# A change to a kernel

A Trainium2 kernel in raw Bass. Each change is traced through the code before it is run; then its result is given, and at the end why.

## The inputs

From the reference program:

~~~python
D_MODEL = 1024
BATCH = 1
SEQ = 512
DEPTH = 1
CHUNK = 64
Q_BLOCK = 128
POOL_WIDTH = D_MODEL // 2
POOL_WINDOWS = (2, 4, 8, 16)
N_POOL_GROUPS = len(POOL_WINDOWS)
POOL_GROUP = POOL_WIDTH // N_POOL_GROUPS
SB_HEAD_DIM = 64
SB_HEADS = (D_MODEL // 2) // SB_HEAD_DIM
SB_WIDTH = SB_HEADS * SB_HEAD_DIM
IN_WIDTH = POOL_WIDTH + 3 * SB_WIDTH
N_BRANCHES = 2
D_FF = 4 * D_MODEL
RMS_EPS = 1e-6
DEPTH_2 = 2
N_META = 16
N_A_LAYERS = DEPTH_2 // 2
N_B_LAYERS = DEPTH_2 - N_A_LAYERS
NORM_EPS = 1e-6
GDN_QK_HEADS = 8
GDN_V_HEADS = 16
GDN_DK = 128
GDN_DV = 128
GDN_CONV = 4
GDN_CHUNK = 64
GDN_QK_W = GDN_QK_HEADS * GDN_DK
GDN_V_W = GDN_V_HEADS * GDN_DV
GDN_CONV_W = 2 * GDN_QK_W + GDN_V_W
GDN_IN_W = GDN_CONV_W + GDN_V_W + 2 * GDN_V_HEADS
MLA_HEADS = 16
MLA_NOPE = 128
MLA_ROPE = 64
MLA_V = 128
MLA_Q_RANK = 256
MLA_KV_RANK = 128
MLA_QK = MLA_NOPE + MLA_ROPE
MLA_V_W = MLA_HEADS * MLA_V
MLA_IN_W = MLA_Q_RANK + MLA_V_W
ROPE_THETA = 10000.0
def setup_inputs(seed=0):
    out = dict(first_inputs(seed))
    for name, value in second_inputs(seed + 1).items():
        if name != "x":
            out[name + "_2"] = value
    return out
def setup_inputs(seed=0):
    import zlib
    import numpy as np
    out = dict(_drawn_inputs(seed))
    spreads = {}
    factors = {'pool_scale': 3.732,
     'b_gate': 8.0,
     'g_post_mix': 3.021,
     'g_pre_mlp': 3.278,
     'g_post_mlp': 3.426,
     'pre_norm_2': 2.696,
     'post_norm_2': 3.822,
     'gdn_out_norm_2': 5.064,
     'kv_norm_2': 5.725,
     'kv_latent_norm_2': 5.904,
     'mla_q_latent_norm_2': 8.0}
    for name, (base, spread) in spreads.items():
        noise = np.random.default_rng([zlib.crc32(name.encode()), seed]).standard_normal(out[name].shape)
        drawn = base * np.exp(spread * noise) if base else spread * noise
        out[name] = __import__('jax').numpy.asarray(drawn.astype(out[name].dtype))
    for name, factor in factors.items():
        out[name] = (out[name] * factor).astype(out[name].dtype)
    return out
~~~

## The kernel

This version passes the check below. Parts that the changes do not touch are left out, as marked.

~~~python
import concourse.bass as bass
import numpy as np
from concourse import mybir
from contextlib import ExitStack
F32 = mybir.dt.float32
FR = mybir.dt.float32r
BF16 = mybir.dt.bfloat16
ALU = mybir.AluOpType
ACT = mybir.ActivationFunctionType
AX = mybir.AxisListType
P = 128
D = 1024
KT = D // P
SEQ, META = 512, 16
T = META + SEQ
# ... lines 16 to 18 left out
AHEAD = 2
NG = 4
HG = 4
CHUNKS = 5
LATER = CHUNKS - 1
BIG = 1.0e18
P_U = 0
P_PAIR = P_U + 4
P_GATE = P_PAIR + 16
P_BR = P_GATE + 12
P_OUT = P_BR + 8
# ... lines 30 to 55 left out
def build(nc, A, out):
    ctx = ExitStack()
    with ctx:
# ... lines 59 to 62 left out
        X = sb("x_res", KT * T)[:].rearrange("p (k t) -> p k t", k=KT)
# ... lines 64 to 76 left out
        HS = sb("h_split", 2 * KT * T, FR)[:].rearrange("p (h k t) -> p h k t", h=2, k=KT)
# ... lines 78 to 82 left out
        F = sb("work", 9408)
        with nc.sbuf_tensor("y_split", [P, 2 * KT * T], FR) as yt:
            Y = yt[:].rearrange("p (h k t) -> p h k t", h=2, k=KT)
        OV = sb("ov", 2 * KT * T)
# ... lines 87 to 92 left out
        PS = ctx.enter_context(nc.psum_tensor("ps", [P, 8, 512], F32))
# ... lines 94 to 98 left out
        N1 = norm_scratch(F, 6208, SEQ)
        N2 = norm_scratch(OV, 0, T)
        N2r = norm_scratch(OV, 0, SEQ)
# ... lines 102 to 117 left out
        mixf = F[:, 0:4096].rearrange("p (k t) -> p k t", k=KT)
        acc1 = F[:, 0:4096].rearrange("p (k t) -> p k t", k=KT)
# ... lines 120 to 123 left out
        accT = F[:, 0:KT * T].rearrange("p (k t) -> p k t", k=KT)
        QKV = F[:, KT * T:2 * KT * T].rearrange("p (k t) -> p k t", k=KT)
# ... lines 126 to 144 left out
        zrow = (OV[:, 3584:3584 + T], qs_f[:, 0:T], F[:, 8448:8448 + T], AX2[:, 2560:2560 + T])
# ... lines 146 to 163 left out
        def sem(name):
            if name not in sems:
                sems[name] = ctx.enter_context(nc.semaphore(name))
            return sems[name]
        landed = [sem(f"landed{i}") for i in range(RING)]
        hi_ready = sem("hi_ready")
        lo_ready = sem("lo_ready")
        used = sem("panel_used")
        def mat(i, n=P):
            return mats[0:n, i, 0:n]
        def col(name, i=0, n=P):
            return cols[0:n, COL[name] + i:COL[name] + i + 1]
        def turn(p, i, length):
            return p if i is None else p + i * length
        def split_high(act, p, i=None, length=0):
            s = p % RING
            rounds = 16 * (p // RING + 1)
            act.wait_ge(landed[s], rounds if i is None else rounds + i * (16 * length // RING))
            if p >= RING:
                act.wait_ge(used, turn(p - RING + 1, i, length))
            act.activation(wsp[:, s, 0, :], raw[:, s, :], ACT.Copy).then_inc(hi_ready, 1)
        def split_low(pool, p, i=None, length=0):
            s = p % RING
            pool.wait_ge(hi_ready, turn(p + 1, i, length))
            pool.tensor_tensor(wsp[:, s, 1, :], raw[:, s, :], wsp[:, s, 0, :].bitcast(F32),
                               ALU.subtract).then_inc(lo_ready, 1)
        def mm3(pe, o, wh, wl, xh, xl, start, stop):
            pe.matmul(o, wh, xh, start=start, stop=False)
            pe.matmul(o, wh, xl, start=False, stop=False)
            return pe.matmul(o, wl, xh, start=False, stop=stop)
# ... lines 194 to 198 left out
        def panel(p, kt):
            s = p % RING
            c = slice(kt * P, (kt + 1) * P)
            return wsp[:, s, 0, c], wsp[:, s, 1, c]
        def tile_512(pe, p, b, x, i=None, length=0, x_ready=None, signal=True):
            pe.wait_ge(lo_ready, turn(p + 1, i, length))
            for kt in range(KT):
                if x_ready is not None:
                    pe.wait_ge(*split_ready(x_ready, kt + 1))
                last = mm3(pe, PS[:, b, :], *panel(p, kt), x[:, 0, kt, META:T], x[:, 1, kt, META:T],
                           kt == 0, kt == KT - 1)
            last.then_inc(used, 1)
        def tile_T(pe, p, b, x, i=None, length=0, x_ready=None):
            pe.wait_ge(lo_ready, turn(p + 1, i, length))
            for kt in range(KT):
                if x_ready is not None:
                    pe.wait_ge(*split_ready(x_ready, kt + 1))
                last = mm3t(pe, b, *panel(p, kt), x, kt, kt == 0, kt == KT - 1)
            last.then_inc(used, 1)
        NORMS = ["n1", "nA", "n2", "nB", "n3", "nC", "n4", "nD"]
        SPLITS = ["n1", "n2", "n3", "n4", "n5"]
        ADDS = ["nA", "nB", "nC", "nD"]
        ON_PE = ["n2", "n3", "n4"]
        ON_DVE = ["n1", "nA", "nB", "nC", "nD"]
        def nth(tag, k, per=KT, among=NORMS):
            return per * among.index(tag) + k
        def split_ready(tag, k):
            return sem("norm_lo"), nth(tag, k, among=SPLITS)
        def added(tag, k):
            return sem("norm_added_pool" if k % 2 else "norm_added"), nth(tag, k // 2 + 1, KT // 2, among=ADDS)
        def squares_read(tag, k):
# ... lines 230 to 249 stand in the diff
                    pe.wait_ge(sem("norm_sq"), nth(tag, kt + 1))
                    for a in range(2 if wide else 1):
                        w = HALF if wide else SEQ
                        last = pe.matmul(PS[:, b + a, 0:w], mat(m), N["sq"][kt % 2][:, a * w:(a + 1) * w],
# ... lines 254 to 256 left out
            pe.wait_ge(*squares_read(tag, KT - 1))
            if wide:
                pe.matmul(PS[:, b, 0:HALF], mat(m), N["sum"][:, 0:HALF], start=True, stop=True)
                last = pe.matmul(PS[:, b + 1, 0:HALF], mat(m), N["sum"][:, HALF:T], start=True, stop=True)
# ... lines 261 to 263 left out
        def norm_rsqrt(act, tag, N, wide, b=4):
            if tag in ON_PE:
                act.wait_ge(*squares_read(tag, KT - 1))
            else:
                act.wait_ge(sem("norm_mean"), nth(tag, 1, 1, among=ON_DVE))
            src = acc2(b) if wide else PS[:, b, :]
            dst = two(N["rs"]) if wide else N["rs"]
            act.activation(dst, src, ACT.Ln, bias=col("eps")).then_inc(sem("norm_ln"), 1)
            act.wait_ge(sem("norm_ln"), nth(tag, 1, 1))
            act.activation(N["rs"], N["rs"], ACT.Exp, scale=-0.5).then_inc(sem("norm_rs"), 1)
        def norm_apply(dve, tag, src, gain, N, lo_at, need=None):
            dve.wait_ge(sem("norm_rs"), nth(need or tag, 1, 1))
            for kt in range(KT + 1):
                if kt < KT:
                    if kt >= 2:
                        dve.wait_ge(*split_ready(tag, kt - 1))
# ... lines 280 to 282 left out
                if kt:
                    dve.wait_ge(sem("norm_hi"), nth(tag, kt, among=SPLITS))
# ... lines 285 to 287 left out
        def norm_high(act, tag, N, at):
            for kt in range(KT):
                act.wait_ge(sem("norm_scaled"), nth(tag, kt + 1, among=SPLITS))
                act.activation(at(0, kt), N["tmp"][kt % 2], ACT.Copy).then_inc(sem("norm_hi"), 1)
        def norm_add(dve, tag, src, gain, N, c):
            dve.wait_ge(sem("norm_rs"), nth(tag, 1, 1))
            for kt in range(KT):
# ... lines 295 to 299 left out
                if kt % 2 == 0:
                    dve.wait_ge(sem("norm_branch"), nth(tag, kt + 1, among=ADDS))
# ... lines 302 to 304 left out
        def norm_add_odd(pool, tag, N, c):
            for kt in range(1, KT, 2):
                pool.wait_ge(sem("norm_branch"), nth(tag, kt + 1, among=ADDS))
                pool.tensor_tensor(X[:, kt, c], X[:, kt, c], N["tmp"][1], ALU.add)\
                    .then_inc(sem("norm_added_pool"), 1)
        REAL, ALL = slice(META, T), slice(0, T)
# ... lines 311 to 331 left out
                return ap.rearrange("p (q two b) -> p q two b", two=2, b=2 ** l)[:, :, odd, :]
            return ap.rearrange("p h (q two b) -> p h q two b", two=2, b=2 ** l)[:, :, :, odd, :]
        def gst(i, n, k):
            return i * n + k
# ... lines 336 to 342 stand in the diff
                sp.dma_start(raw[:, p, :], A["w"][p]).then_inc(landed[p], 16)
            sp.dma_start(wp_raw, A["w_pool"]).then_inc(sem("small_in"), 16)
            sp.dma_start(wba_raw, A["w_ba"]).then_inc(sem("small_in"), 16)
            sp.dma_start(X[:, :, 0:META], A["meta"]).then_inc(sem("late_in"), 16)
            sp.dma_start(conv_w[:, :], A["conv"]).then_inc(sem("late_in"), 16)
            sp.dma_start(rows_ab[:, :], A["rows"]).then_inc(sem("late_in"), 16)
            sp.dma_start(rope, A["rope"]).then_inc(sem("late_in"), 16)
            rounds = STREAM // RING
            with sp.Fori(0, rounds - 1) as i:
                for s in range(RING):
                    sp.wait_ge(lo_ready, i * RING + s + 1)
                    sp.dma_start(raw[:, s, :], A["w"][bass.ds(i * RING + RING + s, 1)]
                                 .rearrange("a p n -> p (a n)")).then_inc(landed[s], 16)
            for p in range(rounds * RING, STREAM):
                sp.wait_ge(lo_ready, p - RING + 1)
                sp.dma_start(raw[:, p % RING, :], A["w"][p]).then_inc(landed[p % RING], 16)
            for k in range(KT):
                sp.wait_ge(*added("nD", k))
                sp.dma_start(out[:, k, :], X[:, k, META:T]).then_inc(sem("stored"), 16)
            sp.wait_ge(sem("stored"), 16 * KT)
        @block.gpsimd
        def _(pool):
# ... lines 365 to 376 left out
            with pool.Fori(0, NG) as g:
                for j in range(8):
                    split_low(pool, P_GDN + AHEAD + j, g, 16)
                for c in range(CHUNKS):
# ... lines 381 to 389 left out
                    pool.tensor_tensor(C0[c % 2][0:n, :, 0:n], m,
                                       mats[0:n, LEVEL, 0:n].unsqueeze(1).to_broadcast([n, HG, n]),
                                       ALU.mult).then_inc(sem("g_c0"), 1)
                for s, (l, c) in enumerate(STEPS):
# ... lines 394 to 398 left out
                    pool.tensor_tensor(CL[s % 2][0:n, :, 0:n], M[c][0:n, :, 0:n],
                                       mats[0:n, LEVEL + l, 0:n].unsqueeze(1).to_broadcast([n, HG, n]),
                                       ALU.mult).then_inc(sem("g_cl"), 1)
                for j in range(8, 16):
                    split_low(pool, P_GDN + AHEAD + j, g, 16)
            norm_add_odd(pool, "nC", N2, ALL)
            pool.memset(F[:, 0:KT * T], 0.0).then_inc(sem("acc_zero"), 1)
            for p in range(P_KV + AHEAD, P_MLA + AHEAD):
                split_low(pool, p)
            with pool.Fori(0, NG) as g:
                for j in range(12):
                    split_low(pool, P_MLA + AHEAD + j, g, 12)
            norm_add_odd(pool, "nD", N2r, REAL)
# ... lines 412 to 425 stand in the diff
            act.activation(wp_s[:, 0, :], wp_raw, ACT.Copy).then_inc(sem("wp_hi"), 1)
            act.activation(wba_s[:, 0, :, :], wba_raw.rearrange("p (k n) -> p k n", k=KT), ACT.Copy)\
               .then_inc(sem("wp_hi"), 1)
            act.activation(wba_all[:, 512:608], mats[:, ONES, 0:96], ACT.Copy).then_inc(sem("wp_hi"), 1)
            norm_rsqrt(act, "n1", N1, False)
            norm_high(act, "n1", N1, hs(REAL))
            for g in range(4):
                split_high(act, P_U + g + AHEAD)
                act.wait_ge(used, P_U + g + 1)
                if g:
                    act.wait_ge(sem("pool_lo"), g)
                act.activation(pa[:, PADC:], PS[:, g % 2, :], ACT.Copy).then_inc(sem("proj_ev"), 1)
# ... lines 438 to 442 left out
                act.activation(Y[:, 0, g, REAL], pool_r, ACT.Copy).then_inc(sem("pool_y"), 1)
            with act.Fori(0, 4) as i:
                for j, dst in enumerate((qf, kf, vf)):
                    split_high(act, P_PAIR + AHEAD + j, i, 4)
                    act.wait_ge(used, turn(P_PAIR + j + 1, i, 4))
                    if j == 0:
                        act.wait_ge(sem("pool_y_lo"), 4)
                    act.activation(dst, PS[:, j, :], ACT.Copy, scale=0.125 if j == 0 else 1.0)\
                       .then_inc(sem("proj_ev"), 1)
                split_high(act, P_PAIR + AHEAD + 3, i, 4)
                for j in range(2):
# ... lines 454 to 470 left out
                    if j == 0:
                        act.wait_ge(used, turn(P_PAIR + 4, i, 4))
# ... lines 473 to 483 left out
            with act.Fori(0, 3) as i:
                for j in range(4):
                    b = j % 2
                    split_high(act, P_GATE + AHEAD + j, i, 4)
                    act.wait_ge(used, turn(P_GATE + j + 1, i, 4))
                    act.activation(ge[b], PS[:, b, :], ACT.Exp, scale=-1.0, bias=negb[:, bass.ds(4 + 4 * i + j, 1)])\
                       .then_inc(sem("sig_exp"), 1)
                    sigmoid(act, gst(i, 4, 4 + j + 1), ge[b],
                            gates[:, bass.ds(4 + 4 * i + j, 1), :].rearrange("p a t -> p (a t)"))
            with act.Fori(0, 2) as i:
                for j in range(4):
                    split_high(act, P_BR + AHEAD + j, i, 4)
# ... lines 496 to 510 stand in the diff
                    split_high(act, P_FF + AHEAD + m, r, 16)
                    act.wait_ge(used, turn(P_FF + m + 1, r, 16))
                    if m >= 2:
                        act.wait_ge(sem("ff_sq"), gst(r, 8, m - 1))
                    act.activation(relu[b], PS[:, m % 4, :], ACT.Relu).then_inc(sem("ff_relu"), 1)
                    act.wait_ge(sem("ff_relu"), c)
# ... lines 517 to 523 stand in the diff
            norm_rsqrt(act, "n3", N2, True)
            norm_high(act, "n3", N2, hs(ALL))
            act.wait_ge(sem("ba_rows"), 1)
            act.activation(two(ba_f[0:32, :]), PS[0:32, 6:8, 0:HALF], ACT.Copy).then_inc(sem("ba_copy"), 1)
# ... lines 528 to 545 left out
            with act.Fori(0, NG) as g:
                def lnexp(t):
                    sigmoid(act, nth_conv(g, t), ee[t % 2], ee[t % 2])
                def l2_square(t):
# ... lines 550 to 552 left out
                    act.activation(l2s[t % 2], QKV[:, t, :], ACT.Square).then_inc(sem("l2_sq"), 1)
# ... lines 554 to 562 left out
                for t in range(8):
                    split_high(act, P_GDN + AHEAD + t, g, 16)
                    act.wait_ge(used, turn(P_GDN + t + 1, g, 16))
# ... lines 566 to 587 left out
                def decays(c):
# ... lines 589 to 597 left out
                    act.wait_ge(sem("g_eabs"), gst(g, CHUNKS * HG, (c + 1) * HG))
# ... lines 599 to 619 left out
                def norm_o(c):
# ... lines 621 to 623 left out
                    if c:
                        act.wait_ge(sem("g_store"), at - 1)
                    act.activation(RO[:, :, 0:n], bank(2, n), ACT.Ln, bias=col("eps")).then_inc(sem("g_oln"), 1)
# ... lines 627 to 629 left out
                def exp_z(t):
                    act.wait_ge(sem("z_copy"), gst(g, 4, t + 1))
                    if t:
                        act.wait_ge(sem("z_silu"), gst(g, 4, t))
                    act.activation(zsig, zrow[t], ACT.Exp, scale=-1.0).then_inc(sem("sig_exp"), 1)
# ... lines 635 to 640 stand in the diff
                    n = tokens(c)[1]
                    at = gst(g, CHUNKS, c + 1)
                    if c < 4:
                        split_high(act, P_GDN + AHEAD + 8 + c, g, 16)
                    if c:
                        act.wait_ge(sem("g_gr2"), gst(g, LATER, c))
# ... lines 647 to 658 left out
                    act.activation(SQO[:, :, 0:n], bank(4, n), ACT.Square).then_inc(sem("g_sqo"), 1)
                    if c != 3:
                        sigmoid_z(min(c, 3))
                norm_o(CHUNKS - 1)
                split_high(act, P_GDN + AHEAD + 12, g, 16)
                for t in range(4):
# ... lines 665 to 671 stand in the diff
            split_high(act, P_KV + AHEAD)
            norm_high(act, "n4", N2, hs(ALL))
            act.wait_ge(used, P_KV + 1)
            act.activation(two(N2["sq"][0]), acc2(0), ACT.Square).then_inc(sem("lat_act"), 1)
            act.wait_ge(sem("lat_pe"), 1)
            act.activation(two(rt[0]), acc2(6), ACT.Ln, bias=col("eps")).then_inc(sem("lat_act"), 1)
# ... lines 678 to 683 left out
            act.wait_ge(used, P_KV + 3)
            norm_high(act, "n5", N2, hs(ALL))
            for t in range(2):
                split_high(act, P_KV + AHEAD + 3 + t)
                act.wait_ge(used, P_KV + 3 + t + 1)
                act.activation(N2r["sq"][t], PS[:, t, :], ACT.Square).then_inc(sem("lat_act"), 1)
            act.wait_ge(sem("lat_pe"), 2)
            act.activation(N2r["rs"], PS[:, 4, :], ACT.Ln, bias=col("eps")).then_inc(sem("lat_act"), 1)
            act.wait_ge(sem("lat_act"), 7)
            act.activation(N2r["rs"], N2r["rs"], ACT.Exp, scale=-0.5).then_inc(sem("lat_act"), 1)
            for t in range(2):
                act.wait_ge(sem("lat_dve"), 6 + 2 * t)
                act.activation(cq[:, 0, t, :], N2r["tmp"][t], ACT.Copy).then_inc(sem("lat_act"), 1)
            SCALE = float(192 ** -0.5)
            with act.Fori(0, NG) as g:
# ... lines 699 to 703 left out
                act.wait_ge(used, turn(P_MLA + 2, g, 12))
# ... lines 705 to 751 left out
                for t in range(4):
                    act.wait_ge(sem("z_y"), gst(g, 4, 16 + t + 1))
                    if t == 0:
                        act.wait_ge(sem("m_o"), gst(g, 16, 16))
# ... lines 756 to 762 stand in the diff
            def heads(ap, n, w):
                return ap.unsqueeze(2).to_broadcast([n, HG, w])
            def mat_h(i, n):
                return mats[0:n, i, 0:n].unsqueeze(1).to_broadcast([n, HG, n])
# ... lines 767 to 770 left out
            def bank(b, n, w, parts=HG):
                return PS[0:n, b, 0:parts * P].rearrange("p (h n) -> p h n", h=parts)[:, :, 0:w]
            dve.memset(tiny[:, 8:9], 0.0).then_inc(sem("br_free"), 2)
            dve.memset(tiny[:, 9:10], 0.0).then_inc(sem("mix_ev"), 2)
# ... lines 775 to 788 left out
            for g in range(4):
                dve.wait_ge(sem("proj_ev"), g + 1)
                src, w = pa, 1
                for k in range(g + 1):
# ... lines 793 to 798 left out
                    src, w = dst, 2 * w
# ... lines 800 to 802 left out
                dve.scalar_tensor_tensor(out=pool_r, in0=src[:, PADC:], scalar=1.0 / w, in1=pa[:, PADC:],
                                         op0=ALU.mult, op1=ALU.subtract).then_inc(sem("pool_a"), 1)
# ... lines 805 to 847 left out
            with dve.Fori(0, 2) as i:
                for j in range(4):
                    b, c = j % 2, gst(i, 4, j + 1)
                    def gate(at):
                        return gates[:, bass.ds(4 * i + j + at, 1), :].rearrange("p a t -> p (a t)")
                    dve.wait_ge(used, turn(P_BR + j + 1, i, 4))
                    dve.tensor_tensor(br_a[b], PS[:, 2 * b, :], gate(0), ALU.mult).then_inc(sem("br_t"), 1)
                    dve.tensor_tensor(br_b[b], PS[:, 2 * b + 1, :], gate(8), ALU.mult)\
# ... lines 856 to 858 left out
                    dve.tensor_tensor(br_a[b], br_a[b], br_b[b], ALU.add).then_inc(sem("br_sum"), 1)
                    dve.wait_ge(sem("br_hi"), c)
                    def at(part):
# ... lines 862 to 878 stand in the diff
                    dve.tensor_tensor(relu2[b], relu[b], relu[b], ALU.mult).then_inc(sem("ff_sq"), 1)
                    dve.wait_ge(sem("ff_sq"), c)
                    dve.wait_ge(sem("ff_hi"), c)
                    dve.tensor_tensor(Y[:, 1, m, REAL], relu2[b], Y[:, 0, m, REAL].bitcast(F32), ALU.subtract)\
                       .then_inc(sem("ff_lo"), 1)
                for m in range(8):
                    dve.wait_ge(used, turn(P_FF + 8 + m + 1, r, 16))
# ... lines 886 to 892 stand in the diff
            ba = PS[:, 6, 0:160].rearrange("p (c n) -> p c n", c=CHUNKS)
            dve.wait_ge(sem("ba_act"), 1)
            dt_row = rows_ab[:, 16:32].unsqueeze(1).to_broadcast([P, CHUNKS, 16])
            dve.tensor_tensor(ba_e[:, 1, :, :], ba[:, :, 16:32], dt_row, ALU.add).then_inc(sem("ba_dve"), 1)
            dve.tensor_scalar(ba_e[:, 0, :, :], ba_e[:, 0, :, :], 1.0, None, ALU.add).then_inc(sem("ba_dve"), 1)
# ... lines 898 to 901 left out
            dve.scalar_tensor_tensor(out=ba_e[:, 1, :, :], in0=ba_e[:, 1, :, :], scalar=0.0,
                                     in1=ba_e[:, 2, :, :], op0=ALU.max, op1=ALU.add).then_inc(sem("ba_dve"), 1)
            dve.wait_ge(sem("ba_dve"), 4)
            dve.wait_ge(sem("ba_act"), 2)
            dve.tensor_tensor(ba_e[:, 1, :, :], ba_e[:, 1, :, :],
                              al_e.unsqueeze(1).to_broadcast([P, CHUNKS, 16]), ALU.mult).then_inc(sem("ba_dve"), 1)
            dve.wait_ge(sem("ba_dve"), 5)
            dve.tensor_scalar(sm[:, 1, :, :], ba_e[:, 1, :, :], -1.0, None, ALU.mult).then_inc(sem("ba_dve"), 1)
# ... lines 910 to 914 left out
            dve.tensor_tensor(sm[:, 3, :, :], sm[:, 3, :, :], sm[:, 0, :, :], ALU.mult).then_inc(sem("ba_dve"), 1)
# ... lines 916 to 918 left out
            dve.memset(tiny[:, 8:9], 0.0).then_inc(sem("g_add"), 8)
            with dve.Fori(0, NG) as g:
# ... lines 921 to 923 left out
                dve.tensor_copy(cwg[:, :], conv_w[:, bass.ds(32 * g, 32)]).then_inc(sem("g_smg"), 1)
# ... lines 925 to 928 left out
                def gated(t):
                    dve.wait_ge(sem("sigmoid"), nth_conv(g, t))
                    dve.tensor_tensor(QKV[:, t, :], cv[t % 2], ee[t % 2], ALU.mult).then_inc(sem("g_act"), 1)
# ... lines 932 to 980 left out
                for s in range(NS + 1):
# ... lines 982 to 994 left out
                    if s < CHUNKS:
# ... lines 996 to 998 left out
                        dve.tensor_tensor(a, a, mat_h(TRI_U, n), ALU.mult).then_inc(sem("g_at2"), 1)
# ... lines 1000 to 1008 left out
                def store(c):
                    o, n = tokens(c)
                    dve.wait_ge(sem("g_ro"), gst(g, CHUNKS, c + 1))
                    dve.tensor_tensor(QKV[:, 4:8, o:o + n], bank(4, P, n), RO[:, :, 0:n], ALU.mult)\
                       .then_inc(sem("g_store"), 1)
                def copy_z(t):
                    dve.wait_ge(used, turn(P_GDN + 8 + t + 1, g, 16))
                    dve.tensor_copy(two(zrow[t]), acc2(6)).then_inc(sem("z_copy"), 1)
                def silu_z(t):
# ... lines 1018 to 1028 stand in the diff
                       .then_inc(sem("z_lo"), 1)
                for c in range(CHUNKS):
                    o, n = tokens(c)
                    at, later = gst(g, CHUNKS, c + 1), gst(g, LATER, c)
# ... lines 1033 to 1037 left out
                    dve.tensor_tensor(VB[0:n, :, :], bank(1, n, P), heads(smg[0:n, 0, c, :], n, P), ALU.mult)\
# ... lines 1039 to 1047 left out
                    if c < LATER:
                        if c:
                            dve.wait_ge(sem("g_su"), later)
                        for q in range(2):
                            dve.tensor_tensor(KD[0:n, 2 * q:2 * q + 2, :],
                                              PS[0:n, 0, q * P:(q + 1) * P].unsqueeze(1).to_broadcast([n, 2, P]),
                                              smg[0:n, 4, c, 2 * q:2 * q + 2].unsqueeze(2).to_broadcast([n, 2, P]),
                                              ALU.mult).then_inc(sem("g_kd"), 1)
                    if c:
# ... lines 1057 to 1061 left out
                        dve.tensor_tensor(by_pair(QD[:, :, 0:n]), by_pair(QD[:, :, 0:n]),
                                          pairs(QKV[:, 0:2, o:o + n], P, n), ALU.mult).then_inc(sem("g_qd"), 1)
# ... lines 1064 to 1068 left out
                    if c < LATER:
                        dve.wait_ge(sem("g_su"), gst(g, LATER, c + 1))
                        if c:
                            dve.wait_ge(sem("g_s1"), gst(g, LATER - 1, c))
                            dve.tensor_tensor(S, SD, bank(5, P, P), ALU.add).then_inc(sem("g_s"), 1)
                        else:
# ... lines 1075 to 1088 stand in the diff
                    if m % 2 == 0:
                        dve.wait_ge(used, turn(P_GDN + 12 + m // 2 + 1, g, 16))
                    dve.wait_ge(sem("g_add"), gst(g, 8, m + 1))
                    dve.tensor_tensor(two(accT[:, m, :]), two(accT[:, m, :]), acc2(2 * (m % 2)), ALU.add)\
                       .then_inc(sem("g_add"), 1)
            norm_sum(dve, "nC", N2)
            norm_add(dve, "nC", lambda k: accT[:, k, :], "post_norm_0", N2, ALL)
            norm_apply(dve, "n4", lambda k: X[:, k, :], "kv_norm", N2, hs(ALL))
            dve.wait_ge(sem("lat_act"), 3)
            dve.scalar_tensor_tensor(out=two(rt[1]), in0=acc2(0), scalar=col("kv_latent_norm"), in1=two(rt[0]),
                                     op0=ALU.mult, op1=ALU.mult).then_inc(sem("lat_dve"), 1)
# ... lines 1100 to 1102 left out
            dve.wait_ge(used, P_KV + 3)
            dve.tensor_tensor(two(rk[0]), acc2(2), two(rope[:, 0, :]), ALU.mult).then_inc(sem("lat_dve"), 1)
            dve.tensor_tensor(two(rk[1]), acc2(4), two(rope[:, 1, :]), ALU.mult).then_inc(sem("lat_dve"), 1)
            dve.wait_ge(sem("lat_dve"), 4)
            dve.tensor_tensor(krope, rk[0], rk[1], ALU.add).then_inc(sem("lat_dve"), 1)
            norm_apply(dve, "n5", lambda k: X[:, k, :], "pre_norm_1", N2, hs(ALL), need="n4")
            for t in range(2):
                dve.wait_ge(sem("lat_act"), 8)
                dve.scalar_tensor_tensor(out=N2r["tmp"][t], in0=PS[:, t, :], scalar=col("q_latent_norm", t),
                                         in1=N2r["rs"], op0=ALU.mult, op1=ALU.mult).then_inc(sem("lat_dve"), 1)
# ... lines 1113 to 1116 left out
            dve.memset(tiny[:, 8:9], 0.0).then_inc(sem("m_add"), 8)
            with dve.Fori(0, NG) as g:
                dve.wait_ge(used, turn(P_MLA + 1, g, 12))
# ... lines 1120 to 1122 left out
                dve.wait_ge(used, turn(P_MLA + 3, g, 12))
# ... lines 1124 to 1138 left out
                def gate_y(t):
                    dve.wait_ge(sem("z_silu"), gst(g, 4, 16 + t + 1))
                    dve.wait_ge(sem("m_oev"), gst(g, 16, 4 * t + 4))
                    dve.tensor_tensor(mz[t], QN[:, t, :], mz[t], ALU.mult).then_inc(sem("z_y"), 1)
# ... lines 1143 to 1188 left out
                for m in range(8):
                    if m % 2 == 0:
                        dve.wait_ge(used, turn(P_MLA + 7 + m // 2 + 1, g, 12))
                    dve.wait_ge(sem("m_add"), gst(g, 8, m + 1))
                    dve.tensor_tensor(accT[:, m, REAL], accT[:, m, REAL], PS[:, m % 4, :], ALU.add)\
                       .then_inc(sem("m_add"), 1)
            norm_sum(dve, "nD", N2r)
            norm_add(dve, "nD", lambda k: accT[:, k, REAL], "post_norm_1", N2r, REAL)
        @block.tensor
        def _(pe):
            def quads(b, h, n, w):
                return PS[0:n, b, h * P:h * P + w]
            def pool_map(g):
                pe.wait_ge(sem("wp_lo"), 1)
                pe.wait_ge(sem("pool_lo"), g + 1)
                c = slice(g * P, (g + 1) * P)
                mm3(pe, PS[:, 2, :], wp_s[:, 0, c], wp_s[:, 1, c], pool_c[0], pool_c[1], True, True)\
# ... lines 1206 to 1217 stand in the diff
            pe.wait_ge(sem("const_act"), 5)
            with pe.Fori(0, 4) as i:
                for j in range(3):
                    tile_512(pe, P_PAIR + j, j, HS, i, 4)
                def scores(j):
                    r = slice(64 * j, 64 * j + 64)
# ... lines 1224 to 1249 left out
                pe.wait_ge(sem("proj_ev"), gst(i, 3, 4 + 2))
                scores(0)
                tile_512(pe, P_PAIR + 3, 0, HS, i, 4)
                pe.wait_ge(sem("proj_ev"), gst(i, 3, 4 + 3))
# ... lines 1254 to 1268 left out
            with pe.Fori(0, 2) as i:
                for j in range(4):
                    pe.wait_ge(lo_ready, turn(P_BR + j + 1, i, 4))
                    pe.wait_ge(sem("br_free"), gst(i, 4, j + 1))
                    for kt in range(KT):
                        last = mm3(pe, PS[:, 2 * (j % 2) + kt // 4, :], *panel(P_BR + j, kt),
                                   Y[:, 0, kt, REAL], Y[:, 1, kt, REAL], kt % 4 == 0, kt % 4 == 3)
                    last.then_inc(used, 1)
            pe.wait_ge(sem("br_lo"), 8)
            with pe.Fori(0, 2) as i:
                for j in range(4):
                    pe.wait_ge(sem("mix_ev"), gst(i, 4, j + 1))
# ... lines 1281 to 1287 stand in the diff
                    pe.wait_ge(*split_ready("n2", kt + 1))
                    for m in range(2):
                        last = mm3(pe, PS[:, m, :], *panel(P_FF + m, kt), HS[:, 0, kt, REAL], HS[:, 1, kt, REAL],
                                   kt == 0, kt == KT - 1)
                        if kt == KT - 1:
                            last.then_inc(used, 1)
                for m in range(2, 8):
                    if m >= 4:
                        pe.wait_ge(sem("ff_relu"), gst(r, 8, m - 3))
                    else:
                        pe.wait_ge(sem("ff_add"), gst(r, 8, m + 5))
                    tile_512(pe, P_FF + m, m % 4, HS, r, 16)
                pe.wait_ge(sem("ff_relu"), gst(r, 8, 8))
                for m in range(8):
                    if m >= 4:
                        pe.wait_ge(sem("ff_add"), gst(r, 8, 8 + m - 3))
                    pe.wait_ge(lo_ready, turn(P_FF + 8 + m + 1, r, 16))
                    for kt in range(KT):
                        if m == 0:
                            pe.wait_ge(sem("ff_lo"), gst(r, 8, kt + 1))
# ... lines 1308 to 1313 stand in the diff
                pe.wait_ge(*split_ready("n3", kt + 1))
                w = [wba_all[:, part * 256 + 32 * kt:part * 256 + 32 * kt + P] for part in range(2)]
                last = mm3t(pe, 6, *w, HS, kt, kt == 0, kt == KT - 1)
            last.then_inc(sem("ba_rows"), 1)
# ... lines 1318 to 1328 left out
            with pe.Fori(0, NG) as g:
# ... lines 1330 to 1337 left out
                for t in range(8):
                    if t < 2:
                        pe.wait_ge(sem("g_add"), gst(g, 8, 8))
# ... lines 1341 to 1505 left out
                        pe.wait_ge(sem("g_store"), at - 1)
# ... lines 1507 to 1522 left out
                for t in range(4):
                    pe.wait_ge(lo_ready, turn(P_GDN + 12 + t + 1, g, 16))
                    for half in range(2):
                        m = 2 * t + half
                        if m >= 2:
                            pe.wait_ge(sem("g_add"), gst(g, 8, 8 + m - 1))
# ... lines 1529 to 1533 left out
                    last.then_inc(used, 1)
            norm_mean(pe, "nC", N2, True)
            norm_mean(pe, "n4", N2, True)
            pe.wait_ge(lo_ready, P_KV + 3)
            pe.wait_ge(sem("norm_rs"), nth("n4", 1, 1))
            for kt in range(KT):
                pe.wait_ge(*split_ready("n4", kt + 1))
                for t in range(3):
                    last = mm3t(pe, 2 * t, *panel(P_KV + t, kt), HS, kt, kt == 0, kt == KT - 1)
                    if kt == KT - 1:
                        last.then_inc(used, 1)
            pe.wait_ge(sem("lat_act"), 1)
            for a in range(2):
                last = pe.matmul(PS[:, 6 + a, 0:HALF], mat(MEAN_128), N2["sq"][0][:, a * HALF:(a + 1) * HALF],
# ... lines 1548 to 1550 left out
            for t in range(2):
                tile_512(pe, P_KV + 3 + t, t, HS, x_ready="n5" if t == 0 else None)
            pe.wait_ge(sem("lat_act"), 6)
            pe.wait_ge(sem("lat_dve"), 5)
            for t in range(2):
                last = pe.matmul(PS[:, 4, :], mat(MEAN_256), N2r["sq"][t], start=t == 0, stop=t == 1)
# ... lines 1557 to 1565 stand in the diff
                                   True, True)
                last.then_inc(sem("m_kn"), 1)
                s = P_MLA % RING
                for c in range(CHUNKS):
                    o = tokens(c)[0]
                    pe.wait_ge(sem("kn_ev"), gst(g, 4, c // 2 + 1))
                    last = mm3(pe, PS[:, c, :], ckv[:, 0, o:o + P], ckv[:, 1, o:o + P],
                               wsp[:, s, 0, 512:1024], wsp[:, s, 1, 512:1024], True, True)
                last.then_inc(used, 1)
                for q in range(2):
                    pe.wait_ge(lo_ready, turn(P_MLA + 1 + q + 1, g, 12))
# ... lines 1577 to 1586 left out
                    last.then_inc(used, 1)
# ... lines 1588 to 1635 left out
                for t in range(4):
                    pe.wait_ge(lo_ready, turn(P_MLA + 7 + t + 1, g, 12))
                    for half in range(2):
                        m = 2 * t + half
                        if m >= 4:
                            pe.wait_ge(sem("m_add"), gst(g, 8, 8 + m - 3))
                        for kt in range(4):
                            if m == 0:
                                pe.wait_ge(sem("z_lo"), gst(g, 4, 16 + kt + 1))
                            last = mm3(pe, PS[:, m % 4, :], *panel(P_MLA + 7 + t, 4 * half + kt),
# ... lines 1646 to 1652 stand in the diff
def host_layout(inp):
    f = {k: np.asarray(v) for k, v in inp.items()}
    def feature_major(x):
        return np.ascontiguousarray(x.T.reshape(-1, P, x.shape[0]).transpose(1, 0, 2))
# ... lines 1657 to 1734 left out
def kernel(**inputs):
# ... lines 1736 to 1739 left out
    A = {k[3:]: nc.dram_tensor(k, v.shape, mybir.dt.from_np(v.dtype), kind="ExternalInput").ap()
# ... lines 1741 to 1746 left out
~~~

## The check

Each version is built for the chip and then run in the instruction-level simulator with its race detector on. The run must end, and the outputs must be finite and agree with the reference within bounds. A version can fail by a data race, a semaphore race, a deadlock, NaN or inf, wrong values, a read of memory that it has not written, or a refusal by the build. The simulator fills memory that was never written with NaN and refuses most reads of bytes that still belong to an earlier tile.

## Change 1, to the kernel above

~~~diff
--- before.py
+++ after.py
@@ -230,20 +230,24 @@
             if tag in ON_PE:
                 return sem("norm_acc"), nth(tag, k + 1, among=ON_PE)
             return sem("norm_sum"), nth(tag, max(1, k), KT - 1, among=ON_DVE)
+        def norm_square(act, tag, src, N, kt, ready=None):
+            if ready is not None:
+                act.wait_ge(*ready(kt))
+            if kt >= 2:
+                act.wait_ge(*squares_read(tag, kt - 2))
+            act.activation(N["sq"][kt % 2], src(kt), ACT.Square).then_inc(sem("norm_sq"), 1)
         def norm_squares(act, tag, src, N, ready=None):
             for kt in range(KT):
-                if ready is not None:
-                    act.wait_ge(*ready(kt))
-                if kt >= 2:
-                    act.wait_ge(*squares_read(tag, kt - 2))
-                act.activation(N["sq"][kt % 2], src(kt), ACT.Square).then_inc(sem("norm_sq"), 1)
+                norm_square(act, tag, src, N, kt, ready)
+        def norm_sum_step(dve, tag, N, kt):
+            dve.wait_ge(sem("norm_sq"), nth(tag, kt + 1))
+            if kt > 1:
+                dve.wait_ge(*squares_read(tag, kt - 1))
+            dve.tensor_tensor(N["sum"], N["sq"][0] if kt == 1 else N["sum"], N["sq"][kt % 2],
+                              ALU.add).then_inc(sem("norm_sum"), 1)
         def norm_sum(dve, tag, N):
             for kt in range(1, KT):
-                dve.wait_ge(sem("norm_sq"), nth(tag, kt + 1))
-                if kt > 1:
-                    dve.wait_ge(*squares_read(tag, kt - 1))
-                dve.tensor_tensor(N["sum"], N["sq"][0] if kt == 1 else N["sum"], N["sq"][kt % 2],
-                                  ALU.add).then_inc(sem("norm_sum"), 1)
+                norm_sum_step(dve, tag, N, kt)
         def norm_mean(pe, tag, N, wide, b=4, m=MEAN_D):
             if tag in ON_PE:
                 for kt in range(KT):
@@ -336,7 +340,8 @@
         block = ctx.enter_context(nc.Block())
         @block.sync
         def _(sp):
-            sp.dma_start(X[:, :, META:T], A["x"]).then_inc(sem("x_in"), 16)
+            for q in range(4):
+                sp.dma_start(X[:, 2 * q:2 * q + 2, META:T], A["x"][:, 2 * q:2 * q + 2, :]).then_inc(sem(f"x_in{q}"), 16)
             sp.dma_start(cols[:, :], A["cols"]).then_inc(sem("consts_in"), 16)
             sp.dma_start(mats, A["mats"]).then_inc(sem("consts_in"), 16)
             for p in range(RING):
@@ -412,14 +417,13 @@
         @block.scalar
         def _(act):
             act.preload_act_table_set("natural_log_exp_and_others")
+            norm_squares(act, "n1", lambda k: X[:, k, REAL], N1, ready=lambda k: (sem(f"x_in{k // 2}"), 16))
             act.wait_ge(sem("consts_in"), 32)
             act.activation(ones_r[:, 0, :], mats[:, NEG_TRI, :], ACT.Copy).then_inc(sem("const_act"), 1)
             act.activation(ones_r[:, 1, :], mats[:, NEG_ONES, :], ACT.Copy).then_inc(sem("const_act"), 1)
             act.activation(mats_b[:, 0, :], mats[:, IDENT, :], ACT.Copy).then_inc(sem("const_act"), 1)
             act.activation(mats_b[:, 1, :], mats[:, MASK_SB, :], ACT.Copy).then_inc(sem("const_act"), 1)
             act.activation(mats_b[:, 2, :], mats[:, MASK_MLA, :], ACT.Copy).then_inc(sem("const_act"), 1)
-            act.wait_ge(sem("x_in"), 16)
-            norm_squares(act, "n1", lambda k: X[:, k, REAL], N1)
             for p in range(AHEAD):
                 split_high(act, p)
             act.wait_ge(sem("small_in"), 32)
@@ -496,15 +500,20 @@
                     act.wait_ge(sem("br_sum"), gst(i, 4, j + 1))
                     act.activation(HS[:, 0, bass.ds(4 * i + j, 1), REAL].rearrange("p a t -> p (a t)"),
                                    br_a[j % 2], ACT.Copy).then_inc(sem("br_hi"), 1)
-            with act.Fori(0, 2) as i:
-                for j in range(4):
-                    split_high(act, P_OUT + AHEAD + j, i, 4)
-            norm_squares(act, "nA", lambda k: mixf[:, k, :], N1, ready=lambda k: (sem("mix_ev"), 2 + k + 1))
+            def square_mix(m):
+                norm_square(act, "nA", lambda k: mixf[:, k, :], N1, m, lambda k: (sem("mix_ev"), 2 + k + 1))
+            for m in range(8):
+                split_high(act, P_OUT + AHEAD + m)
+                if m:
+                    square_mix(m - 1)
+            square_mix(7)
             norm_rsqrt(act, "nA", N1, False)
             norm_squares(act, "n2", lambda k: X[:, k, REAL], N1, ready=lambda k: added("nA", k))
             norm_rsqrt(act, "n2", N1, False)
             norm_high(act, "n2", N1, hs(REAL))
-            with act.Fori(0, 4) as r:
+            def square_ff(m):
+                norm_square(act, "nB", lambda k: acc1[:, k, :], N1, m, lambda k: (sem("ff_add"), 8 + 24 + k + 1))
+            def ff_round(r, last=False):
                 for m in range(8):
                     b = m % 2
                     c = gst(r, 8, m + 1)
@@ -517,7 +526,12 @@
                     act.activation(Y[:, 0, m, REAL], relu[b], ACT.Square).then_inc(sem("ff_hi"), 1)
                 for m in range(8):
                     split_high(act, P_FF + AHEAD + 8 + m, r, 16)
-            norm_squares(act, "nB", lambda k: acc1[:, k, :], N1, ready=lambda k: (sem("ff_add"), 8 + 24 + k + 1))
+                    if last and m:
+                        square_ff(m - 1)
+            with act.Fori(0, 3) as r:
+                ff_round(r)
+            ff_round(3, last=True)
+            square_ff(7)
             norm_rsqrt(act, "nB", N1, False)
             act.wait_ge(sem("late_in"), 64)
             norm_squares(act, "n3", lambda k: X[:, k, :], N2, ready=lambda k: added("nB", k))
@@ -635,6 +649,7 @@
                 def sigmoid_z(t):
                     sigmoid(act, nth_z(g, t), zsig, zsig)
                 def high_y(t):
+                    act.wait_ge(sem("z_y0"), gst(g, 4, t + 1))
                     act.wait_ge(sem("z_y"), gst(g, 4, t + 1))
                     act.activation(Y[:, 0, t, :], zrow[t], ACT.Copy).then_inc(sem("z_hi"), 1)
                 for c in range(CHUNKS):
@@ -665,7 +680,7 @@
                     high_y(t)
                 for t in range(1, 4):
                     split_high(act, P_GDN + AHEAD + 12 + t, g, 16)
-            norm_squares(act, "nC", lambda k: accT[:, k, :], N2, ready=lambda k: (sem("g_add"), 8 * (NG + 1)))
+            norm_squares(act, "nC", lambda k: accT[:, k, :], N2, ready=lambda k: (sem("g_add"), 8 * NG + k + 1))
             norm_rsqrt(act, "nC", N2, True)
             norm_squares(act, "n4", lambda k: X[:, k, :], N2, ready=lambda k: added("nC", k))
             norm_rsqrt(act, "n4", N2, True)
@@ -756,7 +771,7 @@
                     act.activation(Y[:, 0, t, REAL], mz[t], ACT.Copy).then_inc(sem("z_hi"), 1)
                 for t in range(2, 5):
                     split_high(act, P_MLA + AHEAD + 7 + t, g, 12)
-            norm_squares(act, "nD", lambda k: accT[:, k, REAL], N2r, ready=lambda k: (sem("m_add"), 8 * (NG + 1)))
+            norm_squares(act, "nD", lambda k: accT[:, k, REAL], N2r, ready=lambda k: (sem("m_add"), 8 * NG + k + 1))
             norm_rsqrt(act, "nD", N2r, False)
         @block.vector
         def _(dve):
@@ -862,17 +877,17 @@
                         return HS[:, part, bass.ds(4 * i + j, 1), REAL].rearrange("p a t -> p (a t)")
                     dve.tensor_tensor(at(1), br_a[b], at(0).bitcast(F32), ALU.subtract)\
                        .then_inc(sem("br_lo"), 1)
-            with dve.Fori(0, 2) as i:
-                for j in range(4):
-                    dve.wait_ge(used, turn(P_OUT + j + 1, i, 4))
-                    dve.tensor_copy(mixf[:, bass.ds(4 * i + j, 1), :].rearrange("p a t -> p (a t)"),
-                                    PS[:, j % 2, :]).then_inc(sem("mix_ev"), 1)
-            norm_sum(dve, "nA", N1)
+            for m in range(8):
+                dve.wait_ge(used, P_OUT + m + 1)
+                dve.tensor_copy(mixf[:, m, :], PS[:, m % 2, :]).then_inc(sem("mix_ev"), 1)
+                if m >= 2:
+                    norm_sum_step(dve, "nA", N1, m - 1)
+            norm_sum_step(dve, "nA", N1, 7)
             norm_add(dve, "nA", lambda k: mixf[:, k, :], "g_post_mix", N1, REAL)
             norm_apply(dve, "n2", lambda k: X[:, k, REAL], "g_pre_mlp", N1, hs(REAL))
             dve.wait_ge(sem("acc_zero"), 1)
             dve.memset(tiny[:, 8:9], 0.0).then_inc(sem("ff_add"), 8)
-            with dve.Fori(0, 4) as r:
+            def ff_round(r, last=False):
                 for m in range(8):
                     b, c = m % 2, gst(r, 8, m + 1)
                     dve.wait_ge(sem("ff_relu"), c)
@@ -886,7 +901,12 @@
                     dve.wait_ge(sem("ff_add"), gst(r, 8, m + 1))
                     dve.tensor_tensor(acc1[:, m, :], acc1[:, m, :], PS[:, m % 4, :], ALU.add)\
                        .then_inc(sem("ff_add"), 1)
-            norm_sum(dve, "nB", N1)
+                    if last and m >= 2:
+                        norm_sum_step(dve, "nB", N1, m - 1)
+            with dve.Fori(0, 3) as r:
+                ff_round(r)
+            ff_round(3, last=True)
+            norm_sum_step(dve, "nB", N1, 7)
             norm_add(dve, "nB", lambda k: acc1[:, k, :], "g_post_mlp", N1, REAL)
             dve.wait_ge(sem("late_in"), 64)
             norm_apply(dve, "n3", lambda k: X[:, k, :], "pre_norm_0", N2, hs(ALL))
@@ -1018,11 +1038,13 @@
                     dve.wait_ge(sem("z_copy"), gst(g, 4, t + 1))
                     dve.wait_ge(sem("sigmoid"), nth_z(g, t))
                     dve.tensor_tensor(zrow[t], zrow[t], zsig, ALU.mult).then_inc(sem("z_silu"), 1)
-                def gate_y(t):
+                def gate_y(t, c):
+                    r = slice(0, T - P) if c < LATER else slice(T - P, T)
                     dve.wait_ge(sem("z_silu"), gst(g, 4, t + 1))
-                    dve.wait_ge(sem("g_store"), gst(g, CHUNKS, CHUNKS))
-                    dve.scalar_tensor_tensor(out=zrow[t], in0=QKV[:, 4 + t, :], scalar=col("out_norm"),
-                                             in1=zrow[t], op0=ALU.mult, op1=ALU.mult).then_inc(sem("z_y"), 1)
+                    dve.wait_ge(sem("g_store"), gst(g, CHUNKS, c + 1))
+                    dve.scalar_tensor_tensor(out=zrow[t][:, r], in0=QKV[:, 4 + t, r], scalar=col("out_norm"),
+                                             in1=zrow[t][:, r], op0=ALU.mult, op1=ALU.mult)\
+                       .then_inc(sem("z_y0") if c < LATER else sem("z_y"), 1)
                 def low_y(t):
                     dve.wait_ge(sem("z_hi"), gst(g, 4, t + 1))
                     dve.tensor_tensor(Y[:, 1, t, :], zrow[t], Y[:, 0, t, :].bitcast(F32), ALU.subtract)\
@@ -1075,14 +1097,17 @@
                             dve.tensor_copy(S, bank(5, P, P)).then_inc(sem("g_s"), 1)
                     if c != 3:
                         clamp(dve, nth_z(g, min(c, 3)), zsig)
+                for t in range(3):
+                    gate_y(t, LATER - 1)
                 silu_z(3)
-                store(CHUNKS - 1)
-                gate_y(0)
-                gate_y(1)
+                gate_y(3, LATER - 1)
+                store(LATER)
+                gate_y(0, LATER)
+                gate_y(1, LATER)
+                gate_y(2, LATER)
                 low_y(0)
-                gate_y(2)
+                gate_y(3, LATER)
                 low_y(1)
-                gate_y(3)
                 low_y(2)
                 low_y(3)
                 for m in range(8):
@@ -1206,12 +1231,19 @@
                     .then_inc(sem("pool_mm"), 1)
             pe.wait_ge(sem("consts_in"), 32)
             norm_mean(pe, "n1", N1, False)
-            for g in range(4):
-                if g >= 2:
-                    pe.wait_ge(sem("proj_ev"), g - 1)
-                tile_512(pe, P_U + g, g % 2, HS, x_ready="n1" if g == 0 else None)
-                if g:
-                    pool_map(g - 1)
+            pe.wait_ge(lo_ready, P_U + 2)
+            for kt in range(KT):
+                pe.wait_ge(*split_ready("n1", kt + 1))
+                for m in range(2):
+                    last = mm3(pe, PS[:, m, :], *panel(P_U + m, kt), HS[:, 0, kt, REAL], HS[:, 1, kt, REAL],
+                               kt == 0, kt == KT - 1)
+                    if kt == KT - 1:
+                        last.then_inc(used, 1)
+            for g in range(2, 4):
+                pe.wait_ge(sem("proj_ev"), g - 1)
+                tile_512(pe, P_U + g, g % 2, HS)
+                pool_map(g - 2)
+            pool_map(2)
             pool_map(3)
             pe.wait_ge(sem("pool_scaled"), 4)
             pe.wait_ge(sem("proj_ev"), 4)
@@ -1281,7 +1313,7 @@
                     tile_512(pe, P_OUT + j, j % 2, HS, i, 4)
             norm_mean(pe, "nA", N1, False)
             norm_mean(pe, "n2", N1, False)
-            with pe.Fori(0, 4) as r:
+            def ff_round(r, last=False):
                 pe.wait_ge(lo_ready, turn(P_FF + 2, r, 16))
                 pe.wait_ge(sem("ff_add"), gst(r, 8, 6))
                 for kt in range(KT):
@@ -1308,6 +1340,9 @@
                         last = mm3(pe, PS[:, m % 4, :], *panel(P_FF + 8 + m, kt), Y[:, 0, kt, REAL], Y[:, 1, kt, REAL],
                                    kt == 0, kt == KT - 1)
                     last.then_inc(used, 1)
+            with pe.Fori(0, 3) as r:
+                ff_round(r)
+            ff_round(3, last=True)
             norm_mean(pe, "nB", N1, False)
             norm_mean(pe, "n3", N2, True)
             for kt in range(KT):
@@ -1557,9 +1592,10 @@
             last.then_inc(sem("lat_pe"), 1)
             pe.wait_ge(sem("lat_dve"), 9)
             with pe.Fori(0, NG) as g:
-                pe.wait_ge(sem("m_add"), gst(g, 8, 8))
                 pe.wait_ge(lo_ready, turn(P_MLA + 1, g, 12))
-                for h in range(HG):
+                for h in (2, 3, 0, 1):
+                    if h == 0:
+                        pe.wait_ge(sem("m_add"), gst(g, 8, 8))
                     for a in range(2):
                         c = slice(a * HALF, (a + 1) * HALF)
                         last = mm3(pe, PS[:, 2 * h + a, 0:HALF], *panel(P_MLA, h), ckv[:, 0, c], ckv[:, 1, c],
@@ -1646,7 +1682,6 @@
                                        Y[:, 0, kt, REAL], Y[:, 1, kt, REAL], kt == 0, kt == 3)
                     last.then_inc(used, 1)
                 pe.wait_ge(lo_ready, turn(P_MLA + 12, g, 12))
-                pe.wait_ge(sem("m_add"), gst(g, 8, 8 + 8))
                 pe.matmul(PS[:, 7, 0:2], panel(P_MLA + 11, 0)[0], cq[:, 0, 0, 0:2],
                           start=True, stop=True).then_inc(used, 1)
             norm_mean(pe, "nD", N2r, False)
~~~

### Trace

1. The hunks, in the diff's order.
- `norm_square` and `norm_sum_step` are factored out, same waits and increments.
- The `x` load becomes four DMAs on `x_in0..3`, and the n1 squares move ahead of `consts_in`.
- nA: squares and sums are interleaved with the P_OUT splits and copies (`mixf`, `mix_ev`, N1).
- nB: the last FF round is peeled on three engines and interleaved the same way.
- `high_y` gains a wait on `z_y0`.
- nC and nD squares wait for `8 * NG + k + 1` instead of `8 * (NG + 1)`.
- `gate_y` is split by columns 0:400 and 400:528, on `z_y0` and `z_y`.
- PE runs panels P_U and P_U+1 together in banks 0 and 1, and the pool maps shift by one.
- MLA heads run in order (2, 3, 0, 1), `m_add` is waited at h == 0, and the wait before the bank 7 matmul goes.

2. `x_in`. Square k waits `x_in{k // 2}` at 16, and DMA q writes rows 2q and 2q+1. Each semaphore has one DMA, so 16 means landed. k=0 needs q=0 and k=7 needs q=3. `norm_apply` reads X only after `norm_rs`, which follows all eight squares. The META columns are a separate DMA. Closed.

3. First PE section. `lo_ready >= 2` covers panels 0 and 1, which ACT splits before `norm_rsqrt`. Could the later `pool_map(0)` block ACT? Tile 2 needs `proj_ev >= 1` and `lo_ready >= 3`; ACT at g=0 does `split_high` of panel 2 and then the copy, so both come. Tile 3 needs `proj_ev` 2, whose copy waits `pool_lo >= 1`; `pool_lo` is an input of `pool_map`, so it does not wait for that map. Even if the left-out lines make ACT await map 0, map 0 comes before tile 3. Bank 2: maps 2 and 3 were already adjacent, with the same waits inside `pool_map`. No cycle appears.

4. nA. At m=3 ACT squares kt=2, waiting `mix_ev >= 5` and `norm_sum` at nA's first step. DVE makes copy 2 (`mix_ev` 5) and then step 1, which needs square 1, made by ACT at m=2. Kt=4 waits step 2, the last reader of sq[0] (holding kt=2). At the end `square_mix(7)` waits `mix_ev` 10 = 2+8, and DVE's step 7 waits square 7. `mixf` is F[0:4096] and N1 begins at 6208, so they do not meet.

5. nB. With r=3, `turn(p, 3, 16)` is p+48 and `gst(3, 8, m+1)` is 24+m+1, the same as the fourth loop trip. Add k brings `ff_add` to 8+24+k+1, the value awaited. `acc1` is F[0:4096], N1 is F from 6208, and Y is elsewhere, so squaring while PE still reads Y touches nothing of Y. Whether `relu` lies clear of N1 is in left-out lines.

6. `gate_y`. Chunk starts: `ckv[:, 0, o:o + P]` must stay inside 528 for c=4, which fits o=400 there, matching T-P=400. `gate_y(t, 3)` waits `g_store` at 5g+4, and the second half waits 5g+5. The `z_silu` for t=3 follows `silu_z(3)`. `high_y` waits both counters at 4g+t+1, and each rises four per g in t order. The MLA counts for `z_y` still start at 16. Nothing open.

7. MLA heads. Heads 2 and 3 write banks 4 to 7; the adds read `PS[:, m % 4, :]`, banks 0 to 3. Banks 0 to 3 are written after `m_add >= 8g+8`. For banks 4 to 7, PE earlier passed `z_lo`, which follows `z_y` and hence `m_oev` of all 16 outputs. At g=0 `lat_dve >= 9` follows the latent reads. The bank 7 matmul also lies outside the add banks. The left-out scores cannot be checked further.

8. nC and nD count. `g_add` starts at 8 and gains 8 per round; after add k of the last round it is 8+24+k+1 = 33+k, equal to `8 * NG + k + 1`. So accT[k] is final and the source read is ordered. What does the square write? `N["sq"][kt % 2]` in N2 or N2r, both `norm_scratch(OV, 0, ...)`.

9. Where is OV? `y_split` is allocated inside a `with` that ends before `OV = sb("ov", 2 * KT * T)`; both are 8448 fp32 words per partition. The freed space is handed out again, so OV lies over Y. `zrow[0]` at OV[3584:4112] fits this: Y's part 0, kt 0..3 is words 0:2112, and part 1 starts at 4224.

10. Is PE finished with Y when the square starts? For nD, ACT's k=0 waits `m_add >= 33`, the first add of g=3. That add waits `used` after panel P_MLA+7, that is after m=0 and m=1 only. PE still runs m=2..7, each reading `Y[:, 0, kt, REAL]` and `Y[:, 1, kt, REAL]` for kt 0..3. m=4 itself waits `m_add >= 33`, the same value that releases the square. Before, the wait for 40 implied every add, and so every matmul, had finished.

11. Do the sq rows fall on the Y words? The body of `norm_scratch` is left out. The names used are sq (2), tmp (2), sum and rs: six rows. At width 512 from offset 0, with no gaps between the rows, this is 0:3072. Y kt=3 REAL is words 1600:2112. With no gaps, even with the sq pair packed last, it begins at 2048 and meets 2048:2112; any earlier position overlaps more. For nC at width 528, sq packed first covers Y kt 0 and 1; packed last it would begin at 2112 and just miss.

12. Does anything else order them? ACT's earlier waits (`z_y`, `m_o`, panel `used` for splits) do not cover the late matmuls: the last `split_high` waits concern slots RING panels back. PE does not wait on `norm_sum` until `norm_mean`. The engines synchronise only through semaphores, as the Trainium skill's architecture page says, so this write and the reads are unordered.

13. Forecast. The counts and banks hold, and no cycle appears. The early nC squares (if sq comes first) and the early nD squares write scratch laid over Y while PE reads it for the output projection. The race detector should report this, at nC or at nD. The residual doubt is the hidden layout of `norm_scratch`.

Verdict before the run: it fails with a data race (chance of passing: 10 in 100).

### Result

The version read memory that it had not written, or went out of bounds.

~~~text
RuntimeError: Attempt to read data for sbuf tensor y_split (id: 27) accessed memory that's potentially conflicting with
  - ov (line 60, 
~~~

## Trying a fix

Steps 9 to 12 found it: `y_split` (id 27) is the tensor read by PE, and `ov` (line 60, message then cut) holds the square scratch. Squares 0 and 1 start too early in nC, and likely nD. Both must wait for add 6, which follows the last Y read.

~~~diff
--- before.py
+++ after.py
@@ -681,5 +681,5 @@
                 for t in range(1, 4):
                     split_high(act, P_GDN + AHEAD + 12 + t, g, 16)
-            norm_squares(act, "nC", lambda k: accT[:, k, :], N2, ready=lambda k: (sem("g_add"), 8 * NG + k + 1))
+            norm_squares(act, "nC", lambda k: accT[:, k, :], N2, ready=lambda k: (sem("g_add"), 8 * NG + max(k, 6) + 1))
             norm_rsqrt(act, "nC", N2, True)
             norm_squares(act, "n4", lambda k: X[:, k, :], N2, ready=lambda k: added("nC", k))
@@ -772,5 +772,5 @@
                 for t in range(2, 5):
                     split_high(act, P_MLA + AHEAD + 7 + t, g, 12)
-            norm_squares(act, "nD", lambda k: accT[:, k, REAL], N2r, ready=lambda k: (sem("m_add"), 8 * NG + k + 1))
+            norm_squares(act, "nD", lambda k: accT[:, k, REAL], N2r, ready=lambda k: (sem("m_add"), 8 * NG + max(k, 6) + 1))
             norm_rsqrt(act, "nD", N2r, False)
         @block.vector
~~~

Count 39 means that add 6 is done. That add waits `used` after the fourth output panel, so the matmuls of m=7 have read Y. Square 7 still waits for 40. No add depends on an nC or nD square, so no cycle arises. The remaining risk is a second fault hidden so far, such as the removed `m_add` wait or the reordered pool maps meeting left-out lines. Chance of passing: 84 in 100.

The patched version passed the check.

The run confirms that holding the squares until count 39 clears the refusal; it shows neither which of nC and nD met it, nor what a chip does, since the patched version was not run on one. Neither hunk was tested alone, and where the squares land in `ov` rests for both norms on the left-out body of `norm_scratch`. The patch cures the fault. It gives up most of the early start: squares 0 and 1 may still precede add 7, but not add 6.

## Why change 1 failed

A count protects what its engine had waited for before the increment. At 40 the old wait stood behind all eight adds, and the seventh add waits `used` of the last output panel, so every read of Y came first; 33 covers only m=0 and 1. The bytes are shared because the `with` around `y_split` closes before `OV` is allocated. A chip would be exposed as well: the Trainium skill's architecture page calls unsynchronised access to the same memory a real hazard, and an overwritten Y feeds wrong sums.

The trace in hindsight. Steps 9 to 12 reached the cause. Step 13 went wrong: "The race detector should report this". It assumed that the data race would be reported first. The check also "refuses most reads of bytes that still belong to an earlier tile"; here the owner was the later tensor, but a PE read of Y after an `ov` write fits that kind of refusal, so a refused read was the better forecast.

Step 10 overstated the window: "PE still runs m=2..7" and its example of m=4 in nD leave out ACT's last `split_high`, whose wait on `used` step 12 mentions but does not count. `RING` is left out, but the loops that advance by four panels with fixed slots need it to divide 4, so in nD that wait covers m=0 to 5, and at most m=6 and 7 are still open. It also left out a limit. From k=2 on, the square waits `squares_read`, hence `norm_sum`, which DVE issues only after all eight adds. So only squares 0 and 1 can run early. Step 11's six rows are inferred from field names. No second fault was named, and the patched version showed none.

To carry over. When a wait is loosened from the last to the first of a series, check what else the old value ordered, here PE's last reads of a tensor whose bytes the newly released write reuses. If the two are separate allocations on the same bytes, this checker may refuse the read as a conflict instead of reporting a race.
